# RWKV block inverse: the level update of M and its transpose becomes a product with I − X, and the PSUM evacuations swap between ScalarE and VectorE

A Trainium2 kernel in raw Bass, reviewed for correctness before it was run.

## The reference

~~~python
import jax
import jax.numpy as jnp
from jax import lax
import numpy as np
D_MODEL = 1024
BATCH = 1
SEQ = 512
DEPTH = 2
HEAD_DIM = 64
BLOCK = 128
SWA_HEADS = D_MODEL // (2 * HEAD_DIM)
SWA_KV_HEADS = SWA_HEADS // 4
SWA_GROUP = SWA_HEADS // SWA_KV_HEADS
WINDOW = 128
RWKV_HEADS = D_MODEL // (2 * HEAD_DIM)
RWKV_DIM = RWKV_HEADS * HEAD_DIM
DECAY_LORA = 64
ICLR_LORA = 64
GATE_LORA = 128
FOX_HEADS = D_MODEL // HEAD_DIM
FOX_DIM = FOX_HEADS * HEAD_DIM
D_FF = 2816
PLE_DIM = 256
N_EVEN = (DEPTH + 1) // 2
N_ODD = DEPTH // 2
NORM_EPS = 1e-6
GN_EPS = 64e-5
L2_EPS = 1e-12
SWA_Q = SWA_HEADS * HEAD_DIM
SWA_KV = SWA_KV_HEADS * HEAD_DIM
SWA_COLS = SWA_Q + 2 * SWA_KV
RWKV_COLS = 3 * RWKV_DIM + DECAY_LORA + ICLR_LORA + GATE_LORA
RWKV_SPLITS = [RWKV_DIM, 2 * RWKV_DIM, 3 * RWKV_DIM,
               3 * RWKV_DIM + DECAY_LORA, 3 * RWKV_DIM + DECAY_LORA + ICLR_LORA]
EVEN_IN = SWA_COLS + RWKV_COLS
EVEN_OUT = SWA_Q + RWKV_DIM
FOX_IN = 3 * FOX_DIM + FOX_HEADS
kernel_name = "hybrid_swa_rwkv7_fox_macaron"
def rms_norm(x, g):
    xf = x.astype(jnp.float32)
    y = xf * lax.rsqrt(jnp.mean(xf * xf, axis=-1, keepdims=True) + NORM_EPS)
    return (y * g.astype(jnp.float32)).astype(x.dtype)
def swiglu(h, w_gu, w_down):
    g, u = jnp.split(h @ w_gu, 2, axis=-1)
    return (jax.nn.silu(g) * u) @ w_down
def alibi_slopes(n):
    return 2.0 ** (-8.0 * jnp.arange(1, n + 1, dtype=jnp.float32) / n)
def sliding_window_attention(q, k, v, sinks):
    b, s = q.shape[:2]
    nb = s // BLOCK
    scale = HEAD_DIM ** -0.5
    qb = q.reshape(b, nb, BLOCK, SWA_KV_HEADS, SWA_GROUP, HEAD_DIM)
    pad = ((0, 0), (BLOCK, 0), (0, 0), (0, 0))
    kp = jnp.pad(k, pad).reshape(b, nb + 1, BLOCK, SWA_KV_HEADS, HEAD_DIM)
    vp = jnp.pad(v, pad).reshape(b, nb + 1, BLOCK, SWA_KV_HEADS, HEAD_DIM)
    kb = jnp.concatenate([kp[:, :-1], kp[:, 1:]], axis=2)
    vb = jnp.concatenate([vp[:, :-1], vp[:, 1:]], axis=2)
    logits = jnp.einsum('bnqhgd,bnkhd->bnhgqk', qb, kb).astype(jnp.float32) * scale
    qi = jnp.arange(BLOCK)[:, None]
    ki = jnp.arange(2 * BLOCK)[None, :]
    dist = qi + BLOCK - ki
    blk = jnp.arange(nb)[:, None, None]
    valid = (dist >= 0) & (dist < WINDOW) & (blk * BLOCK - BLOCK + ki >= 0)
    slopes = alibi_slopes(SWA_HEADS).reshape(SWA_KV_HEADS, SWA_GROUP)
    logits = logits - slopes[:, :, None, None] * dist.astype(jnp.float32)
    logits = jnp.where(valid[None, :, None, None], logits, -jnp.inf)
    sink = sinks.astype(jnp.float32).reshape(SWA_KV_HEADS, SWA_GROUP)[:, :, None]
    m = jnp.maximum(logits.max(axis=-1), sink)
    pr = jnp.exp(logits - m[..., None])
    denom = pr.sum(axis=-1) + jnp.exp(sink - m)
    pr = pr / denom[..., None]
    out = jnp.einsum('bnhgqk,bnkhd->bnqhgd', pr.astype(v.dtype), vb)
    return out.reshape(b, s, SWA_Q)
def rwkv7_time_mix(h, mu, w0, w2, a0, a2, g2, k_k, k_a, r_k, ln_w, ln_b):
    b, s, _ = h.shape
    f32 = jnp.float32
    shifted = jnp.pad(h[:, :-1], ((0, 0), (1, 0), (0, 0)))
    h = h + (shifted - h) * mu
    r, k, v, xw, xa, xg = jnp.split(h, RWKV_SPLITS, axis=-1)
    wlog = -jax.nn.softplus(-(w0 + jnp.tanh(xw) @ w2)) - 0.5
    a = jax.nn.sigmoid(a0 + xa @ a2)
    g = jax.nn.sigmoid(xg) @ g2
    hd = lambda t: t.astype(f32).reshape(b, s, RWKV_HEADS, HEAD_DIM)
    r, k, v, wlog, a = hd(r), hd(k), hd(v), hd(wlog), hd(a)
    kk = k * k_k.astype(f32).reshape(RWKV_HEADS, HEAD_DIM)
    kk = kk / jnp.maximum(jnp.sqrt(jnp.sum(kk * kk, axis=-1, keepdims=True)), L2_EPS)
    k = k * (1.0 + (a - 1.0) * k_a.astype(f32).reshape(RWKV_HEADS, HEAD_DIM))
    decay = jnp.exp(-jnp.exp(wlog))
    def step(state, inp):
        r_t, w_t, k_t, v_t, kk_t, a_t = inp
        s_kk = jnp.einsum('bhij,bhj->bhi', state, kk_t)
        state = (state * w_t[:, :, None, :]
                 - s_kk[..., None] * (kk_t * a_t)[:, :, None, :]
                 + v_t[..., None] * k_t[:, :, None, :])
        return state, jnp.einsum('bhij,bhj->bhi', state, r_t)
    xs = tuple(jnp.moveaxis(t, 1, 0) for t in (r, decay, k, v, kk, a))
    state0 = jnp.zeros((b, RWKV_HEADS, HEAD_DIM, HEAD_DIM), f32)
    _, y = lax.scan(step, state0, xs)
    y = jnp.moveaxis(y, 0, 1)
    mean = jnp.mean(y, axis=-1, keepdims=True)
    var = jnp.mean(jnp.square(y - mean), axis=-1, keepdims=True)
    y = ((y - mean) * lax.rsqrt(var + GN_EPS) * ln_w.astype(f32).reshape(RWKV_HEADS, HEAD_DIM)
         + ln_b.astype(f32).reshape(RWKV_HEADS, HEAD_DIM))
    y = y + jnp.sum(r * k * r_k.astype(f32), axis=-1, keepdims=True) * v
    return (y.reshape(b, s, RWKV_DIM) * g.astype(f32)).astype(h.dtype)
def forgetting_attention(q, k, v, log_f):
    b, s = q.shape[:2]
    nb = s // BLOCK
    scale = HEAD_DIM ** -0.5
    c = jnp.moveaxis(jnp.cumsum(log_f, axis=1), 1, 2)
    key_pos = jnp.arange(s)
    def one_block(n):
        start = n * BLOCK
        qb = lax.dynamic_slice_in_dim(q, start, BLOCK, axis=1)
        cq = lax.dynamic_slice_in_dim(c, start, BLOCK, axis=2)
        logits = (jnp.einsum('bqhd,bkhd->bhqk', qb, k).astype(jnp.float32) * scale
                  + cq[..., None] - c[:, :, None, :])
        qpos = start + jnp.arange(BLOCK)
        logits = jnp.where(key_pos[None, :] <= qpos[:, None], logits, -jnp.inf)
        pr = jax.nn.softmax(logits, axis=-1)
        return jnp.einsum('bhqk,bkhd->bqhd', pr.astype(v.dtype), v)
    out = lax.map(one_block, jnp.arange(nb))
    return jnp.moveaxis(out, 0, 1).reshape(b, s, FOX_DIM)
def setup_inputs(seed: int = 0) -> dict:
    key = jax.random.key(seed)
    k = jax.random.split(key, 30)
    f32 = jnp.float32
    nrm = lambda kk, shape, scale: jax.random.normal(kk, shape, f32) * scale
    gain = lambda kk, shape: 1.0 + 0.05 * jax.random.normal(kk, shape, f32)
    unif = lambda kk, shape, lo, hi: jax.random.uniform(kk, shape, f32, lo, hi)
    return {
        'x': nrm(k[0], (BATCH, SEQ, D_MODEL), 1.0),
        'p': nrm(k[1], (DEPTH, BATCH, SEQ, PLE_DIM), 1.0),
        'ffn1_norm': gain(k[2], (DEPTH, D_MODEL)),
        'ffn1_w_gu': nrm(k[3], (DEPTH, D_MODEL, 2 * D_FF), D_MODEL ** -0.5),
        'ffn1_w_down': nrm(k[4], (DEPTH, D_FF, D_MODEL), D_FF ** -0.5),
        'mix_norm': gain(k[5], (DEPTH, D_MODEL)),
        'ffn2_norm': gain(k[6], (DEPTH, D_MODEL)),
        'ffn2_w_gu': nrm(k[7], (DEPTH, D_MODEL, 2 * D_FF), D_MODEL ** -0.5),
        'ffn2_w_down': nrm(k[8], (DEPTH, D_FF, D_MODEL), D_FF ** -0.5),
        'ple_norm': gain(k[9], (DEPTH, D_MODEL)),
        'ple_w_gate': nrm(k[10], (DEPTH, D_MODEL, D_MODEL), D_MODEL ** -0.5),
        'ple_w_proj': nrm(k[11], (DEPTH, PLE_DIM, D_MODEL), 0.5 * PLE_DIM ** -0.5),
        'even_w_in': nrm(k[12], (N_EVEN, D_MODEL, EVEN_IN), D_MODEL ** -0.5),
        'even_w_out': nrm(k[13], (N_EVEN, EVEN_OUT, D_MODEL), EVEN_OUT ** -0.5),
        'swa_sinks': nrm(k[14], (N_EVEN, SWA_HEADS), 0.5),
        'rwkv_mu': unif(k[15], (N_EVEN, RWKV_COLS), 0.0, 1.0),
        'rwkv_w0': unif(k[16], (N_EVEN, RWKV_DIM), -5.0, -0.5),
        'rwkv_w2': nrm(k[17], (N_EVEN, DECAY_LORA, RWKV_DIM), 0.5 * DECAY_LORA ** -0.5),
        'rwkv_a0': nrm(k[18], (N_EVEN, RWKV_DIM), 0.1),
        'rwkv_a2': nrm(k[19], (N_EVEN, ICLR_LORA, RWKV_DIM), 0.5 * ICLR_LORA ** -0.5),
        'rwkv_g2': nrm(k[20], (N_EVEN, GATE_LORA, RWKV_DIM), GATE_LORA ** -0.5),
        'rwkv_k_k': 0.85 + nrm(k[21], (N_EVEN, RWKV_DIM), 0.05),
        'rwkv_k_a': 1.0 + nrm(k[22], (N_EVEN, RWKV_DIM), 0.05),
        'rwkv_r_k': nrm(k[23], (N_EVEN, RWKV_HEADS, HEAD_DIM), 0.1),
        'rwkv_ln_w': gain(k[24], (N_EVEN, RWKV_DIM)),
        'rwkv_ln_b': nrm(k[25], (N_EVEN, RWKV_DIM), 0.01),
        'fox_w_in': nrm(k[26], (N_ODD, D_MODEL, FOX_IN), D_MODEL ** -0.5),
        'fox_b_f': unif(k[27], (N_ODD, FOX_HEADS), 1.0, 6.0),
        'fox_w_out': nrm(k[28], (N_ODD, FOX_DIM, D_MODEL), FOX_DIM ** -0.5),
        'final_norm': gain(k[29], (D_MODEL,)),
    }
def reference(x, p, ffn1_norm, ffn1_w_gu, ffn1_w_down, mix_norm, ffn2_norm, ffn2_w_gu,
              ffn2_w_down, ple_norm, ple_w_gate, ple_w_proj, even_w_in, even_w_out,
              swa_sinks, rwkv_mu, rwkv_w0, rwkv_w2, rwkv_a0, rwkv_a2, rwkv_g2, rwkv_k_k,
              rwkv_k_a, rwkv_r_k, rwkv_ln_w, rwkv_ln_b, fox_w_in, fox_b_f, fox_w_out,
              final_norm):
    b, s, _ = x.shape
    for i in range(DEPTH):
        j = i // 2
        x = x + 0.5 * swiglu(rms_norm(x, ffn1_norm[i]), ffn1_w_gu[i], ffn1_w_down[i])
        hn = rms_norm(x, mix_norm[i])
        if i % 2 == 0:
            proj = hn @ even_w_in[j]
            qa, ka, va, hb = jnp.split(proj, [SWA_Q, SWA_Q + SWA_KV, SWA_COLS], axis=-1)
            ya = sliding_window_attention(
                qa.reshape(b, s, SWA_HEADS, HEAD_DIM),
                ka.reshape(b, s, SWA_KV_HEADS, HEAD_DIM),
                va.reshape(b, s, SWA_KV_HEADS, HEAD_DIM),
                swa_sinks[j])
            yb = rwkv7_time_mix(hb, rwkv_mu[j], rwkv_w0[j], rwkv_w2[j], rwkv_a0[j], rwkv_a2[j],
                                rwkv_g2[j], rwkv_k_k[j], rwkv_k_a[j], rwkv_r_k[j],
                                rwkv_ln_w[j], rwkv_ln_b[j])
            mixed = jnp.concatenate([ya, yb], axis=-1) @ even_w_out[j]
        else:
            proj = hn @ fox_w_in[j]
            qc, kc, vc, fz = jnp.split(proj, [FOX_DIM, 2 * FOX_DIM, 3 * FOX_DIM], axis=-1)
            log_f = jax.nn.log_sigmoid(fz.astype(jnp.float32) + fox_b_f[j].astype(jnp.float32))
            yc = forgetting_attention(
                qc.reshape(b, s, FOX_HEADS, HEAD_DIM),
                kc.reshape(b, s, FOX_HEADS, HEAD_DIM),
                vc.reshape(b, s, FOX_HEADS, HEAD_DIM),
                log_f)
            mixed = yc @ fox_w_out[j]
        x = x + mixed
        x = x + 0.5 * swiglu(rms_norm(x, ffn2_norm[i]), ffn2_w_gu[i], ffn2_w_down[i])
        gate = jax.nn.sigmoid(rms_norm(x, ple_norm[i]) @ ple_w_gate[i])
        x = x + gate * (p[i] @ ple_w_proj[i])
    return rms_norm(x, final_norm)
_drawn_inputs = setup_inputs
def setup_inputs(seed=0):
    import zlib
    import numpy as np
    out = dict(_drawn_inputs(seed))
    spreads = {}
    factors = {'ple_norm': 29.033,
     'swa_sinks': 3.969,
     'rwkv_w2': 5.012,
     'rwkv_a0': 3.945,
     'rwkv_k_k': 12.282,
     'rwkv_k_a': 2.869,
     'rwkv_ln_w': 3.059,
     'rwkv_ln_b': 8.0,
     'ffn2_norm': 2.943}
    for name, (base, spread) in spreads.items():
        noise = np.random.default_rng([zlib.crc32(name.encode()), seed]).standard_normal(out[name].shape)
        drawn = base * np.exp(spread * noise) if base else spread * noise
        out[name] = jnp.asarray(drawn.astype(out[name].dtype))
    for name, factor in factors.items():
        out[name] = (out[name] * factor).astype(out[name].dtype)
    return out
~~~

## The kernel before

This version passed the check below.

Parts that the change does not touch are left out, as marked.

~~~python
import math
from contextlib import ExitStack
import concourse.bass as bass
from concourse import mybir
F32 = mybir.dt.float32
F32R = mybir.dt.float32r
ALU = mybir.AluOpType
ACT = mybir.ActivationFunctionType
AX = mybir.AxisListType
P = 128
T = 512
DM = 1024
DT = DM // P
FF = 2816
FT = FF // P
HALVES = (12, 10)
PLE = 256
FOX_HEADS = 16
SWA_HEADS = 8
C = 64
NC = T // C
LEVELS = 6
GN_EPS = 64e-5
L2_EPS = 1e-12
KAPPA = math.exp(-0.5)
RP = 4
PAIRS = FOX_HEADS // 2
NB = T // P
MASKED = 1e30
PT = PLE // P
HD = 64
EPS = 1e-6
STAGES = ("ffn1_0", "even_0", "ffn2_0", "ple_0", "ffn1_1", "fox_1", "ffn2_1", "ple_1")
EVEN_SEMAPHORES = """
# ... lines 35 to 40 left out
RWKV_SEMAPHORES = {
# ... lines 42 to 56 left out
class Jobs:
    FIRST = 2
# ... lines 59 to 67 left out
def trunk(nc, dram, out, stages=STAGES):
    ctx = ExitStack()
    with ctx:
        def sb(name, shape, dt=F32, stack=ctx):
            return stack.enter_context(nc.sbuf_tensor(name, shape, dt))
        def sem(name):
            return ctx.enter_context(nc.semaphore(name))
# ... lines 75 to 112 left out
        VECS = sum(v.shape[0] for v in vectors) // P
# ... lines 114 to 124 left out
        def view(name, shape, dt=F32):
            with ExitStack() as s:
                if offset[0]:
                    s.enter_context(nc.sbuf_tensor("ahead_of_" + name, [P, offset[0] // 4], F32))
                t = s.enter_context(nc.sbuf_tensor(name, shape, dt))
            offset[0] += -(-4 * math.prod(shape[1:]) // 32) * 32
            return t
        SCRATCH, W, XN, Y, WORK = 0, 16, 64, 96, 128
# ... lines 133 to 214 left out
        HEADS_BY_DIM, HEADS_BY_TOKEN = [P, 2, 2, T], [P, 2, NC, C]
        HB_PAIR = 2 * (T + 8) * 4 / 1024
# ... lines 217 to 237 left out
        cum_dram = nc.dram_tensor("cum_dram", [FOX_HEADS, T], F32, kind="Internal").ap()
        bank = [ctx.enter_context(nc.psum_tensor(f"bank{b}", [P, T], F32)) for b in range(8)]
# ... lines 240 to 310 left out
        E = {name: sem(name) for name in EVEN_SEMAPHORES}
# ... lines 312 to 333 left out
        def split_hi(act, n, slot, tiles):
            if tiles:
                act.wait_ge(w_loaded[slot], loads_due(n, slot))
                nc.scalar.copy(w_hi[slot][:, 0:tiles], w_raw[slot][:, 0:tiles]).then_inc(w_hi_ready, 1)
        def split_lo(dve, n, slot, tiles):
            if tiles:
                dve.wait_ge(w_hi_ready, n + 1)
                nc.vector.tensor_tensor(w_lo[slot][:, 0:tiles], w_raw[slot][:, 0:tiles],
                                        w_hi[slot][:, 0:tiles].bitcast(F32),
                                        ALU.subtract).then_inc(w_ready, 1)
        def product(dst, slot, first, tiles, hi, lo, before=None, begin=0, end=None):
            for k in range(begin, tiles if end is None else end):
# ... lines 346 to 364 left out
        def gain_lo(dve, norm, d):
# ... lines 366 to 369 left out
            nc.vector.scalar_tensor_tensor(lo[:, ds(d)], x[:, ds(d)], gains[:, norm, ds(d)],
                                           hi[:, ds(d)].bitcast(F32), ALU.mult,
                                           ALU.subtract).then_inc(xn_ready, 1)
        def square_sum(pool, norm):
            pool.wait_ge(x_ready, DT * norm + 1)
# ... lines 375 to 448 left out
        def ffn_scalar(act, st):
# ... lines 450 to 454 left out
            for half, tiles in enumerate(HALVES):
                def up(n, j, slot, ahead):
# ... lines 457 to 460 left out
                    act.wait_ge(prod_ready, j + (h0 + 1))
                    nc.scalar.copy(h_hi[:, ds(j)], prod[:]).then_inc(h_hi_ready, 1)
                each_job(act, f"{st}up{half}", up)
                g0 += tiles
# ... lines 465 to 471 left out
        def ffn_vector(dve, st):
# ... lines 473 to 479 left out
            for half, tiles in enumerate(HALVES):
                def up(n, j, slot, ahead):
# ... lines 482 to 492 left out
                    nc.vector.tensor_tensor(h_lo[:, ds(j)], prod[:], h_hi[:, ds(j)].bitcast(F32),
                                            ALU.subtract).then_inc(h_ready, 1)
                each_job(dve, f"{st}up{half}", up)
                g0 += tiles
# ... lines 497 to 540 left out
        def ple_scalar(act, st):
            norm, m = norms[st], ple_index[st]
            for k in range(PT):
                act.wait_ge(emb_t_ready, PT * m + k + 1)
                nc.scalar.copy(emb_hi[:, k], bank[5 + k][:]).then_inc(emb_hi_ready, 1)
            root(act, norm)
            def job(n, j, slot, ahead):
# ... lines 548 to 553 left out
        def ple_vector(dve, st):
            norm, m = norms[st], ple_index[st]
            for k in range(PT):
                dve.wait_ge(emb_hi_ready, PT * m + k + 1)
                nc.vector.tensor_tensor(emb_lo[:, k], bank[5 + k][:], emb_hi[:, k].bitcast(F32),
                                        ALU.subtract).then_inc(emb_ready, 1)
            inverse(dve, norm)
            dve.wait_ge(rinv_ready, norm + 1)
# ... lines 562 to 592 left out
        def out_split_hi(act, st, j):
# ... lines 594 to 598 left out
            else:
                act.wait_ge(w_loaded[slot], loads_due(n, slot))
            nc.scalar.copy(w_hi[slot][:, out_tiles(j)], w_raw[slot][:, out_tiles(j)]).then_inc(w_hi_ready, 1)
        def out_split_lo(dve, st, j):
            n = jobs.phases[st + "out"][0] + j
            slot = n % 2
            dve.wait_ge(w_hi_ready, n + 1)
            nc.vector.tensor_tensor(w_lo[slot][:, out_tiles(j)], w_raw[slot][:, out_tiles(j)],
                                    w_hi[slot][:, out_tiles(j)].bitcast(F32), ALU.subtract).then_inc(w_ready, 1)
        OUT_BEGUN = {"even": 2 * RP - 2, "fox": PAIRS - 1}
        def out_bank_of(st, j, slot):
# ... lines 610 to 651 left out
        SWA_Q = SWA_HEADS * HD
        HB = SWA_Q + 2 * P
        RD = RP * P
        R_TILE, K_TILE, V_TILE = 0, 1, 2
        HB_TILES = [(t, 2 * h + q) for h in range(2) for t in (K_TILE, R_TILE, V_TILE) for q in range(2)]
        LORA_JOB, HB_JOB, EVEN_JOBS = 2 + RP, 4 + RP, 4 + 4 * RP
        FIRST_WINDOW, APART = 27, 22
# ... lines 659 to 763 left out
        def even_scalar(act, st):
# ... lines 765 to 800 left out
            def values_hi(a):
                act.wait_ge(E["swa_o_done"], a + 1)
                nc.scalar.copy(y_hi[:, a], bank[6][:]).then_inc(y_hi_ready, 1)
            front = rwkv_front_scalar(act, st, 0)
            parts = {"J": step, "E": exponents, "C": copy_pt, "H": values_hi, "F": lambda k: front[k](),
# ... lines 806 to 810 left out
        def even_vector(dve, st):
# ... lines 812 to 842 left out
            def lora():
                dve.wait_ge(banks_free, base + HB_JOB)
                dve.wait_ge(E["lora_zeroed"], 1)
                for t, (diff, mixed) in enumerate(((prod, act_in), (act_out, other))):
                    nc.vector.tensor_tensor(diff[:], lora_in[:, t, 0:T], lora_in[:, t, 1:T + 1],
                                            ALU.subtract).then_inc(E["lora_step"], 1)
                    dve.wait_ge(E["lora_step"], t + 1)
                    mu = rwkv["mu"] + 3 * RP + t
# ... lines 851 to 903 left out
            def values_lo(a):
                dve.wait_ge(y_hi_ready, y0 + a + 1)
                nc.vector.tensor_tensor(y_lo[:, a], bank[6][:], y_hi[:, a].bitcast(F32),
                                        ALU.subtract).then_inc(y_ready, 1)
            def mix(i):
                dve.wait_ge(E["hb_diff"], i + 1)
# ... lines 910 to 922 left out
        def even_pool(pool, st):
# ... lines 924 to 954 left out
            def shift(i):
# ... lines 956 to 959 left out
                nc.gpsimd.tensor_tensor(hb_diff[i % 4][:], hb[:, k, 0:T], hb[:, k, 1:T + 1],
                                        ALU.subtract).then_inc(E["hb_diff"], 1)
            front = rwkv_front_pool(pool, st, 0)
            parts = {"N": normalise, "S": shift, "F": lambda k: front[k]()}
# ... lines 964 to 966 left out
        def seen(e, name, h, q):
            steps = steps_of[name]
            e.wait_ge(R[name], 2 * (h * len(steps) + steps.index(name)) + q + 1)
        def level_seen(e, name, h, level, q):
            e.wait_ge(R[name], 2 * (h * (LEVELS - 1) + level - 1) + q + 1)
        def chunk_seen(e, name, h, first, c, q):
            e.wait_ge(R[name], 2 * (h * (NC - first) + c - first) + q + 1)
        MASK_T, MASK_TI, MASK_0, MASK_LT = 0, 1, 2, 3
        def by_chunk(ap):
            return ap.rearrange("p (c t) -> p c t", t=C)
        def over_chunks(ap, n=NC):
            return ap.rearrange("p (o t) -> p o t", o=1).broadcast_to([P, n, C])
        def per_chunk(ap):
            return ap.rearrange("p (c o) -> p c o", o=1).broadcast_to([P, NC, C])
        def rb(q, k):
            return bank[4 * q + k]
        def front_bank(h, q):
# ... lines 984 to 1055 left out
        def rwkv_front_scalar(act, st, h):
# ... lines 1057 to 1088 left out
            def kq_by_token():
                for q in range(2):
                    seen(act, "kq_turned", h, q)
                    nc.scalar.copy(kf0[h][:, q], by_chunk(front_bank(h, q)[:])).then_inc(R["kq_by_token"], 1)
            def k_by_token():
                for q in range(2):
                    seen(act, "k_turned", h, q)
                    nc.scalar.copy(ktok[h][:, q], by_chunk(front_bank(h, q)[:])).then_inc(R["k_by_token"], 1)
            return kk_squared, sig_w, sig_a, decay, exps, chunk_ends, kq_by_token, k_by_token
        def rwkv_front_vector(dve, st, h):
# ... lines 1099 to 1107 left out
            def k_scaling():
                for q in range(2):
                    seen(dve, "sig_a", h, q)
                    nc.vector.tensor_scalar(bk[h][:, q, 1], tmp1[:, q], 1.0, vec("k_a", h, q),
                                            ALU.subtract, ALU.mult).then_inc(R["ka"], 1)
                for q in range(2):
                    seen(dve, "ka", h, q)
# ... lines 1115 to 1202 left out
        def rwkv_tensor(pe, st):
# ... lines 1204 to 1259 left out
            def f(h):
                for q in range(2):
                    seen(pe, "ak_masked", h, q)
                    tokens_to_tokens(rb(q, 1), [(lambda j, t: akm[t, q, 0, j], lambda j, t: vtok[h][t, q, j])]
                                     ).then_inc(R["f"], 1)
            def xs(h, level):
                for q in range(2):
                    level_seen(pe, "a_level", h, level, q)
                    if level == 1:
                        seen(pe, "m0", h, q)
                    else:
                        level_seen(pe, "m", h, level - 1, q)
                    tokens_to_tokens(rb(q, 2), [(lambda j, t: a_lev[t, q, j], lambda j, t: m_x[t, q, 0, j])]
                                     ).then_inc(R["x"], 1)
            def ms(h, level):
                for q in range(2):
                    level_seen(pe, "x_copied", h, level, q)
                    if level == 1:
                        seen(pe, "mt0", h, q)
                    else:
                        level_seen(pe, "mt", h, level - 1, q)
                    if level + 1 < LEVELS:
                        tokens_to_tokens(rb(q, 3), [(lambda j, t: mt_inv[t, q, j], lambda j, t: m_x[t, q, 1, j])]
                                         ).then_inc(R["mx"], 1)
                    else:
                        pe.sem_inc(R["mx"], 1)
                    tokens_to_tokens(rb(q, 0), [(lambda j, t: m_x[t, q, 1, j], lambda j, t: mt_inv[t, q, j])]
                                     ).then_inc(R["mxt"], 1)
            def w_and_e(h):
                for q in range(2):
                    level_seen(pe, "mt", h, LEVELS - 1, q)
                    seen(pe, "f_copied", h, q)
                    if h:
# ... lines 1293 to 1295 left out
                    for half, chunks in enumerate(halves):
                        for part, src in enumerate((kf0[h], kf1[h])):
                            mm = tokens_to_tokens(rb(q, 1 + half), [(lambda j, t: mt_inv[t, q, j],
                                                                     lambda j, t: src[t, q, j])], 2, part, chunks)
                    mm.then_inc(R["we"], 1)
            def gq(h):
                for q in range(2):
                    seen(pe, "we_copied", h, q)
                    for part, src in enumerate((btok[h], am2[h])):
                        mm = tokens_to_dims((rb(q, 3), rb(q, 0)), [(lambda j, t: m_x[t, q, 0, j],
                                                                    lambda j, t: src[t, q, j])], 2, part)
                    mm.then_inc(R["gq"], 1)
            def hs(h):
                for q in range(2):
                    tokens_to_dims((rb(q, 1), rb(q, 2)),
                                   [(lambda j, t: ktok[h][t, q, j], lambda j, t: vtok[h][t, q, j]),
                                    (lambda j, t: btok[h][t, q, j], lambda j, t: m_x[t, q, 1, j])]
                                   ).then_inc(R["h"], 1)
            def yc(h):
                for q in range(2):
                    seen(pe, "gq_copied", h, q)
                    tokens_to_tokens(rb(q, 3), [(lambda j, t: akm[t, q, 1, j], lambda j, t: vtok[h][t, q, j]),
                                                (lambda j, t: am2[h][t, q, j], lambda j, t: m_x[t, q, 1, j])]
                                     ).then_inc(R["yc"], 1)
            def z(h, c):
                for q in range(2):
                    chunk_seen(pe, "state", h, 1, c, q)
                    for hh in range(2):
                        r = of_head(hh)
                        mm = nc.tensor.matmul(rb(q, 2)[r, c * C:(c + 1) * C], bk[h][r, q, 0, c * C:(c + 1) * C],
                                              am0[h][r, q, c], start=True, stop=True)
                    mm.then_inc(R["z"], 1)
# ... lines 1328 to 1392 left out
            xs(1, 1)
            yz(0, 0)
            ms(1, 1)
            xs(1, 2)
            yz(0, 1)
            ms(1, 2)
            xs(1, 3)
            g(0)
            ms(1, 3)
            xs(1, 4)
            ms(1, 4)
            y_turned(0)
            xs(1, 5)
            ms(1, 5)
            w_and_e(1)
            gq(1)
            hs(1)
            yc(1)
            for c in range(1, NC - 1):
                z(1, c)
                if c > 1:
                    out_begin(pe, st, 0, c - 2, c - 1)
            out_begin(pe, st, 0, NC - 3, OUT_BEGUN["even"])
            yz(1, 0)
            yz(1, 1)
            g(1)
            out_begin(pe, st, 1, 0, OUT_BEGUN["even"])
            y_turned(1)
        def rwkv_scalar(act, st):
            def f_copied(h):
                for q in range(2):
                    seen(act, "f", h, q)
                    nc.scalar.copy(kf1[h][:, q], by_chunk(rb(q, 1)[:])).then_inc(R["f_copied"], 1)
            def x_copied(h, level):
                for q in range(2):
                    level_seen(act, "x", h, level, q)
                    if level > 1:
                        level_seen(act, "mxt", h, level - 1, q)
                    nc.scalar.copy(m_x[:, q, 1], by_chunk(rb(q, 2)[:])).then_inc(R["x_copied"], 1)
            def we_copied(h):
                for q in range(2):
                    seen(act, "we", h, q)
                    for which, scale in ((0, 1.0), (1, -1.0)):
                        for half in range(2):
                            src = rb(q, 1 + half)[:].rearrange("p (j w t) -> p j w t", w=2, t=C)
                            mm = nc.scalar.activation(m_x[:, q, which, half * NC // 2:(half + 1) * NC // 2],
                                                      src[:, :, which], ACT.Copy, scale=scale)
                    mm.then_inc(R["we_copied"], 1)
            def h_copied(h):
                for q in range(2):
                    seen(act, "h", h, q)
                    for odd in range(2):
                        mm = nc.scalar.copy(kf0[h][:, q, odd::2],
                                            rb(q, 1 + odd)[:, 0:T // 2].rearrange("p (c t) -> p c t", t=C))
                    mm.then_inc(R["h_copied"], 1)
            def yc_copied(h):
                for q in range(2):
                    seen(act, "yc", h, q)
                    nc.scalar.copy(kf1[h][:, q], by_chunk(rb(q, 3)[:])).then_inc(R["yc_copied"], 1)
            def g_copied(h):
                for q in range(2):
                    seen(act, "g", h, q)
                    if h:
                        seen(act, "y_weighted", 0, q)
                    nc.scalar.copy(tail_g[:, q], tail_bank(h, q)[:]).then_inc(R["g_copied"], 1)
            def gn_squared(h):
                for q in range(2):
                    seen(act, "y_raw", h, q)
                    if h:
                        seen(act, "gn_summed", 0, q)
                    nc.scalar.activation(tail_sq[:, q], kf1[h][:, q].rearrange("p j t -> p (j t)"), ACT.Square
                                         ).then_inc(R["gn_squared"], 1)
            def gn_std(h):
                for q in range(2):
                    seen(act, "gn_summed", h, q)
                    if h:
                        seen(act, "gn_rinv", 0, q)
                    nc.scalar.activation(gn_dev[:, q], gn_sum[:, q], ACT.Sqrt, bias=gn_eps[:],
                                         scale=1.0 / HD).then_inc(R["gn_std"], 1)
            def y_by_halves(h):
                for q in range(2):
                    seen(act, "y_done", h, q)
                    nc.scalar.copy(y_hi[:, 2 * h + RP + q], tail_y[:, q]).then_inc(y_hi_ready, 1)
            front = rwkv_front_scalar(act, st, 1)
            front[0]()
            f_copied(0)
            front[1]()
            x_copied(0, 1)
            front[2]()
            front[3]()
            front[4]()
            front[5]()
            x_copied(0, 2)
            x_copied(0, 3)
            x_copied(0, 4)
            front[6]()
            x_copied(0, 5)
            front[7]()
            we_copied(0)
            h_copied(0)
            yc_copied(0)
            f_copied(1)
            x_copied(1, 1)
            x_copied(1, 2)
            gn_squared(0)
            x_copied(1, 3)
            g_copied(0)
            gn_std(0)
            x_copied(1, 4)
            x_copied(1, 5)
            y_by_halves(0)
            we_copied(1)
            h_copied(1)
            yc_copied(1)
            gn_squared(1)
            g_copied(1)
            gn_std(1)
            y_by_halves(1)
        def rwkv_vector(dve, st):
            y0 = DT * mixers[st]
            def split(q, banks, w):
                for odd, b in enumerate(banks):
                    yield odd, b[:, 0:NC // 2 * w * C].rearrange("p (i w t) -> p i w t", w=w, t=C)
            def ab_masked(h):
                for q in range(2):
                    seen(dve, "ab", h, q)
                    seen(dve, "masks_scaled", h, q)
                    for hh, src in split(q, (rb(q, 0), rb(q, 1)), 2):
                        for w, dst in enumerate((am0[h], am2[h])):
                            mm = nc.vector.tensor_tensor(dst[:, q, hh::2], src[:, :, w], dst[:, q, hh::2], ALU.mult)
                    mm.then_inc(R["ab_masked"], 1)
            def ak_masked(h):
                pair = masks[:, MASK_T:MASK_TI + 1].rearrange("p (o w) t -> p o w t", o=1).broadcast_to(
                    [P, NC // 2, 2, C])
                for q in range(2):
                    seen(dve, "ak", h, q)
                    if h == 0:
                        dve.wait_ge(E["hb_mixed"], 3 * RP)
                    if h:
                        seen(dve, "yc", 0, q)
                    for hh, src in split(q, (rb(q, 2), rb(q, 3)), 2):
                        mm = nc.vector.tensor_tensor(akm[:, q, :, hh::2].rearrange("p w i t -> p i w t"), src, pair,
                                                     ALU.mult)
                    mm.then_inc(R["ak_masked"], 1)
            def start_inverse(h):
                for q in range(2):
                    seen(dve, "aab", h, q)
                    if h:
                        seen(dve, "yc", 0, q)
                    nc.vector.tensor_tensor(m_x[:, q, 1], by_chunk(rb(q, 0)[:]), over_chunks(masks[:, MASK_0]),
                                            ALU.mult).then_inc(R["init"], 1)
                for q in range(2):
                    seen(dve, "init", h, q)
                    nc.vector.tensor_tensor(m_x[:, q, 0], over_chunks(eye[:]), m_x[:, q, 1], ALU.subtract
                                            ).then_inc(R["m0"], 1)
            def level_done(h, level):
                for q in range(2):
                    if level + 1 < LEVELS:
                        level_seen(dve, "mx", h, level, q)
                        nc.vector.tensor_tensor(m_x[:, q, 0], m_x[:, q, 0], by_chunk(rb(q, 3)[:]), ALU.subtract
                                                ).then_inc(R["m"], 1)
                    else:
                        dve.sem_inc(R["m"], 1)
                    level_seen(dve, "mxt", h, level, q)
                    nc.vector.tensor_tensor(mt_inv[:, q], mt_inv[:, q], by_chunk(rb(q, 0)[:]), ALU.subtract
                                            ).then_inc(R["mt"], 1)
            def gq_copied(h):
                for q in range(2):
                    seen(dve, "gq", h, q)
                    seen(dve, "diag", h, q)
                    for odd, src in split(q, (rb(q, 3), rb(q, 0)), 2):
                        def of(ap):
                            return ap.rearrange("p w (c t) -> p c w t", t=C)[:, odd::2]
                        mm = nc.vector.tensor_tensor(of(bk[h][:, q]), of(kr[h][:, q]), src, ALU.subtract)
                    mm.then_inc(R["gq_copied"], 1)
            def states(h):
                for q in range(2):
                    seen(dve, "h_copied", h, q)
                    nc.vector.memset(am0[h][:, q, 0], 0.0)
                    nc.vector.tensor_copy(am0[h][:, q, 1], kf0[h][:, q, 0]).then_inc(R["state"], 1)
                for c in range(1, NC - 1):
                    for q in range(2):
                        chunk_seen(dve, "z", h, 1, c, q) if h == 0 else dve.wait_ge(
                            R["z"], 2 * ((NC - 2) + c - 1) + q + 1)
                        nc.vector.tensor_tensor(am0[h][:, q, c + 1], rb(q, 2)[:, c * C:(c + 1) * C],
                                                kf0[h][:, q, c], ALU.add).then_inc(R["state"], 1)
            def y_raw(h, q):
                seen(dve, "yz", h, q)
                seen(dve, "yc_copied", h, q)
                for hh, src in split(q, yz_banks(h, q), 1):
                    mm = nc.vector.tensor_tensor(kf1[h][:, q, hh::2], src[:, :, 0], kf1[h][:, q, hh::2], ALU.add)
                mm.then_inc(R["y_raw"], 1)
            def bonus_gated(h):
                for q in range(2):
                    seen(dve, "g_copied", h, q)
                    nc.vector.scalar_tensor_tensor(bonus[h][q][:], bonus[h][q][:], vec("ln_b", h, q), tail_g[:, q],
                                                   ALU.add, ALU.mult).then_inc(R["bonus_gated"], 1)
            def gn_summed(h):
                for q in range(2):
                    seen(dve, "gn_squared", h, q)
                    nc.vector.tensor_reduce(gn_sum[:, q], by_chunk(tail_sq[:, q]), AX.X, ALU.add
                                            ).then_inc(R["gn_summed"], 1)
            def gn_normed(h):
                for q in range(2):
                    seen(dve, "gn_std", h, q)
                    if h:
                        seen(dve, "gn_normed", 0, q)
                    nc.vector.reciprocal(gn_inv[:, q], gn_dev[:, q]).then_inc(R["gn_rinv"], 1)
                for q in range(2):
                    seen(dve, "gn_rinv", h, q)
                    nc.vector.tensor_tensor(by_chunk(tail_n[:, q]), kf1[h][:, q], per_chunk(gn_inv[:, q]), ALU.mult
                                            ).then_inc(R["gn_normed"], 1)
            def y_weighted(h):
                for q in range(2):
                    seen(dve, "y_turned", h, q)
                    nc.vector.scalar_tensor_tensor(tail_y[:, q], tail_bank(h, q)[:], vec("ln_w", h, q), tail_g[:, q],
                                                   ALU.mult, ALU.mult).then_inc(R["y_weighted"], 1)
                for q in range(2):
                    seen(dve, "y_weighted", h, q)
                    nc.vector.tensor_tensor(tail_y[:, q], tail_y[:, q], bonus[h][q][:], ALU.add
                                            ).then_inc(R["y_done"], 1)
            def y_lows(h):
                for q in range(2):
                    dve.wait_ge(y_hi_ready, h * 2 + (y0 + RP + q + 1))
                    nc.vector.tensor_tensor(y_lo[:, 2 * h + RP + q], tail_y[:, q],
                                            y_hi[:, 2 * h + RP + q].bitcast(F32), ALU.subtract
                                            ).then_inc(y_ready, 1)
            front = rwkv_front_vector(dve, st, 1)
            ab_masked(0)
            ak_masked(0)
            start_inverse(0)
            front[0]()
            level_done(0, 1)
            front[3]()
            front[1]()
            level_done(0, 2)
            front[4]()
            front[2]()
            front[5]()
            level_done(0, 3)
            front[6]()
            front[7]()
            front[8]()
            level_done(0, 4)
            front[9]()
            front[10]()
            level_done(0, 5)
            gq_copied(0)
            states(0)
            ab_masked(1)
            ak_masked(1)
            start_inverse(1)
            y_raw(0, 0)
            level_done(1, 1)
            y_raw(0, 1)
            gn_summed(0)
            level_done(1, 2)
            bonus_gated(0)
            gn_normed(0)
            level_done(1, 3)
            level_done(1, 4)
            y_weighted(0)
            y_lows(0)
            level_done(1, 5)
            gq_copied(1)
            states(1)
            y_raw(1, 0)
            y_raw(1, 1)
            gn_summed(1)
            bonus_gated(1)
            gn_normed(1)
            y_weighted(1)
            y_lows(1)
        def rwkv_constants(pool):
            filled = [0]
            def fill(*instructions):
                for step in instructions:
                    step().then_inc(E["masks_filled"], 1)
                    filled[0] += 1
                    pool.wait_ge(E["masks_filled"], filled[0])
            def select(m, op, base, pattern, channel):
                for hh in range(2):
                    half = m[hh * HD:(hh + 1) * HD]
                    fill(lambda: nc.gpsimd.affine_select(out=half, in_=half, compare_op=op, fill=0.0,
                                                         base=base, pattern=pattern,
                                                         channel_multiplier=channel))
            fill(lambda: nc.gpsimd.memset(masks[:], 1.0), lambda: nc.gpsimd.memset(eye[:], 1.0),
                 lambda: nc.gpsimd.memset(chunk_start[:], 1.0),
                 lambda: nc.gpsimd.memset(by_chunk(chunk_start[:])[:, :, 0:1], 0.0),
                 lambda: nc.gpsimd.memset(head_ones[:], 0.0),
                 lambda: nc.gpsimd.memset(head_ones[0:HD, 0:HD], 1.0),
                 lambda: nc.gpsimd.memset(head_ones[HD:P, HD:P], 1.0),
                 lambda: nc.gpsimd.memset(gn_eps[:], GN_EPS))
            select(eye, ALU.is_equal, 0, [[-1, C]], 1)
            select(masks[:, MASK_T], ALU.is_gt, 0, [[1, C]], -1)
            select(masks[:, MASK_TI], ALU.is_ge, 0, [[1, C]], -1)
            for level in range(LEVELS):
                k = 1 << level
                blocks = C // (2 * k)
                m = masks[:, MASK_LT + level].rearrange("p (b t) -> p b t", t=2 * k)
                select(m, ALU.is_ge, 0, [[-2 * k, blocks], [0, 2 * k]], 1)
                select(m, ALU.is_ge, k - 1, [[2 * k, blocks], [0, 2 * k]], -1)
# ... lines 1695 to 1703 left out
        def rwkv_pool(pool, st):
            def start_inverse(h):
                for q in range(2):
                    seen(pool, "ab_masked", h, q)
                    if h:
                        seen(pool, "we", 0, q)
                    nc.gpsimd.tensor_tensor(mt_inv[:, q], am0[h][:, q], over_chunks(masks[:, MASK_LT]), ALU.mult
                                            ).then_inc(R["mt_masked"], 1)
                for q in range(2):
                    seen(pool, "mt_masked", h, q)
                    nc.gpsimd.tensor_tensor(mt_inv[:, q], over_chunks(eye[:]), mt_inv[:, q], ALU.subtract
                                            ).then_inc(R["mt0"], 1)
            def diag(h):
                for q in range(2):
                    seen(pool, "ab", h, q)
                    seen(pool, "ak", h, q)
                    nc.gpsimd.tensor_tensor(by_chunk(kr[h][:, q, 0]), over_chunks(eye[:]),
                                            per_chunk(chunk_end[h][:, q]), ALU.mult).then_inc(R["diag"], 1)
            def a_level(h, level):
                for q in range(2):
                    if level > 1:
                        level_seen(pool, "x", h, level - 1, q)
                    elif h:
                        level_seen(pool, "x", 0, LEVELS - 1, q)
                    nc.gpsimd.tensor_tensor(a_lev[:, q], am0[h][:, q], over_chunks(masks[:, MASK_LT + level]),
                                            ALU.mult).then_inc(R["a_level"], 1)
            front = rwkv_front_pool(pool, st, 1)
# ... lines 1731 to 1743 left out
            diag(1)
            for level in range(2, LEVELS):
                a_level(1, level)
        def unit_cols(u):
            qb = NB - 1 - u
# ... lines 1749 to 1897 left out
        def fox_scalar(act, st):
# ... lines 1899 to 1910 left out
            def values_hi(a):
                act.wait_ge(o_done, a + 1)
                nc.scalar.copy(y_hi[:, ds(a)], bank[6][:]).then_inc(y_hi_ready, 1)
            def iteration(i, project, attend, multiply, ahead_a, ahead_b):
                n = i * 2 + (base + 1)
# ... lines 1916 to 1960 left out
            A, B = 2 * DT, DT
# ... lines 1962 to 1969 left out
        def fox_vector(dve, st):
# ... lines 1971 to 1986 left out
            nc.vector.scalar_tensor_tensor(rms[g], act_in[g], 0.0, prod[g], ALU.min,
                                           ALU.subtract).then_inc(log_f_ready, 1)
            dve.wait_ge(log_f_ready, 1)
            nc.vector.memset(act_out[g], 1.0).then_inc(ones_row_ready, 1)
# ... lines 1991 to 1994 left out
            def values_lo(a):
                dve.wait_ge(y_hi_ready, a + (y0 + 1))
                nc.vector.tensor_tensor(y_lo[:, ds(a)], bank[6][:], y_hi[:, ds(a)].bitcast(F32),
                                        ALU.subtract).then_inc(y_ready, 1)
            def iteration(i, project, attend, multiply, ahead_a, ahead_b):
                n = i * 2 + (base + 1)
                a = i - 1
                slot_a = (base + 1) % 2
                def logits(u):
# ... lines 2004 to 2011 left out
                    for h in range(2):
# ... lines 2013 to 2016 left out
                        nc.vector.scalar_tensor_tensor(
                            fox_logit[:, h, at + qb * P:at + cols], bank[4 + h][:, qb * P:cols], cq[h],
                            fox_cm[:, h, qb], ALU.add, ALU.subtract).then_inc(logit_ready, 1)
                    for h in range(2):
                        dve.wait_ge(logit_ready, a * (2 * NB) + (2 * u + h + 1))
# ... lines 2022 to 2053 left out
            A, B = 2 * DT, DT
# ... lines 2055 to 2211 left out
        def _(act):
# ... lines 2213 to 2220 left out
            for d in range(1, DT, 2):
                act.wait_ge(xt_ready, d + 1)
                nc.scalar.copy(x[:, d], bank[d][:]).then_inc(x_by_scalar, 1)
                act.wait_ge(x_by_vector, d // 2 + 1)
                gain_hi(act, 0, d - 1)
# ... lines 2226 to 2312 left out
def kernel(**inputs):
# ... lines 2314 to 2319 left out
    for name, a in inputs.items():
        arrays[f"in_{name}_dram"] = a = _np.ascontiguousarray(a)
        dram[name] = nc.dram_tensor(f"in_{name}_dram", a.shape, _mybir.dt.from_np(a.dtype),
                                    kind="ExternalInput").ap()
    out = nc.dram_tensor("out_0_dram", (1, T, DM), _mybir.dt.float32, kind="ExternalOutput").ap()
# ... lines 2325 to 2328 left out
~~~

## The change

Each doubling level of the RWKV triangular inverse computed X = A·M, then M·X and its transpose, and VectorE subtracted both from M and Mᵀ. The change forms I − X while X leaves PSUM, so TensorE yields M·(I − X) and its transpose directly, which are the new M and Mᵀ. VectorE then does one subtraction per level and half (`one_less_x`). ScalarE does the two plain PSUM copies (`level_done`), and VectorE's pieces are reordered to fit the new chain.

~~~diff
--- before.py
+++ after.py
@@ -1422,14 +1422,17 @@
             def f_copied(h):
                 for q in range(2):
                     seen(act, "f", h, q)
                     nc.scalar.copy(kf1[h][:, q], by_chunk(rb(q, 1)[:])).then_inc(R["f_copied"], 1)
-            def x_copied(h, level):
-                for q in range(2):
-                    level_seen(act, "x", h, level, q)
-                    if level > 1:
-                        level_seen(act, "mxt", h, level - 1, q)
-                    nc.scalar.copy(m_x[:, q, 1], by_chunk(rb(q, 2)[:])).then_inc(R["x_copied"], 1)
+            def level_done(h, level):
+                for q in range(2):
+                    if level + 1 < LEVELS:
+                        level_seen(act, "mx", h, level, q)
+                        nc.scalar.copy(m_x[:, q, 0], by_chunk(rb(q, 3)[:])).then_inc(R["m"], 1)
+                    else:
+                        act.sem_inc(R["m"], 1)
+                    level_seen(act, "mxt", h, level, q)
+                    nc.scalar.copy(mt_inv[:, q], by_chunk(rb(q, 0)[:])).then_inc(R["mt"], 1)
             def we_copied(h):
                 for q in range(2):
                     seen(act, "we", h, q)
                     for which, scale in ((0, 1.0), (1, -1.0)):
@@ -1476,31 +1479,31 @@
             front = rwkv_front_scalar(act, st, 1)
             front[0]()
             f_copied(0)
             front[1]()
-            x_copied(0, 1)
+            level_done(0, 1)
             front[2]()
             front[3]()
             front[4]()
             front[5]()
-            x_copied(0, 2)
-            x_copied(0, 3)
-            x_copied(0, 4)
+            level_done(0, 2)
+            level_done(0, 3)
+            level_done(0, 4)
             front[6]()
-            x_copied(0, 5)
+            level_done(0, 5)
             front[7]()
             we_copied(0)
             h_copied(0)
             yc_copied(0)
             f_copied(1)
-            x_copied(1, 1)
-            x_copied(1, 2)
+            level_done(1, 1)
+            level_done(1, 2)
             gn_squared(0)
-            x_copied(1, 3)
+            level_done(1, 3)
             g_copied(0)
             gn_std(0)
-            x_copied(1, 4)
-            x_copied(1, 5)
+            level_done(1, 4)
+            level_done(1, 5)
             y_by_halves(0)
             we_copied(1)
             h_copied(1)
             yc_copied(1)
@@ -1544,19 +1547,15 @@
                 for q in range(2):
                     seen(dve, "init", h, q)
                     nc.vector.tensor_tensor(m_x[:, q, 0], over_chunks(eye[:]), m_x[:, q, 1], ALU.subtract
                                             ).then_inc(R["m0"], 1)
-            def level_done(h, level):
-                for q in range(2):
-                    if level + 1 < LEVELS:
-                        level_seen(dve, "mx", h, level, q)
-                        nc.vector.tensor_tensor(m_x[:, q, 0], m_x[:, q, 0], by_chunk(rb(q, 3)[:]), ALU.subtract
-                                                ).then_inc(R["m"], 1)
-                    else:
-                        dve.sem_inc(R["m"], 1)
-                    level_seen(dve, "mxt", h, level, q)
-                    nc.vector.tensor_tensor(mt_inv[:, q], mt_inv[:, q], by_chunk(rb(q, 0)[:]), ALU.subtract
-                                            ).then_inc(R["mt"], 1)
+            def one_less_x(h, level):
+                for q in range(2):
+                    level_seen(dve, "x", h, level, q)
+                    if level > 1:
+                        level_seen(dve, "mxt", h, level - 1, q)
+                    nc.vector.tensor_tensor(m_x[:, q, 1], over_chunks(eye[:]), by_chunk(rb(q, 2)[:]), ALU.subtract
+                                            ).then_inc(R["x_copied"], 1)
             def gq_copied(h):
                 for q in range(2):
                     seen(dve, "gq", h, q)
                     seen(dve, "diag", h, q)
@@ -1620,41 +1619,41 @@
             front = rwkv_front_vector(dve, st, 1)
             ab_masked(0)
             ak_masked(0)
             start_inverse(0)
+            one_less_x(0, 1)
             front[0]()
-            level_done(0, 1)
             front[3]()
+            one_less_x(0, 2)
             front[1]()
-            level_done(0, 2)
             front[4]()
+            one_less_x(0, 3)
             front[2]()
             front[5]()
-            level_done(0, 3)
+            one_less_x(0, 4)
             front[6]()
             front[7]()
             front[8]()
-            level_done(0, 4)
+            one_less_x(0, 5)
             front[9]()
             front[10]()
-            level_done(0, 5)
             gq_copied(0)
             states(0)
             ab_masked(1)
             ak_masked(1)
             start_inverse(1)
+            one_less_x(1, 1)
             y_raw(0, 0)
-            level_done(1, 1)
+            one_less_x(1, 2)
             y_raw(0, 1)
             gn_summed(0)
-            level_done(1, 2)
+            one_less_x(1, 3)
             bonus_gated(0)
             gn_normed(0)
-            level_done(1, 3)
-            level_done(1, 4)
+            one_less_x(1, 4)
+            one_less_x(1, 5)
             y_weighted(0)
             y_lows(0)
-            level_done(1, 5)
             gq_copied(1)
             states(1)
             y_raw(1, 0)
             y_raw(1, 1)
~~~

## The check

The check is the build for the chip, then a run in the instruction-level simulator with its race detector on. The run must end, and the outputs must be finite and agree with the reference within bounds. The ways it can end:

A. it passes
B. a data race: two accesses to the same memory (SBUF, PSUM or DRAM) that nothing orders, a PSUM bank conflict among them
C. a semaphore race: a wait that different increments can meet, or an increment or clear that is not ordered with a wait and can change what the wait sees
D. deadlock or hang: instructions wait on each other for ever, whether the build finds the cycle, the simulator stops, or the run times out
E. NaN or inf turns up in an output or on the way
F. wrong values: finite, but they differ from the reference by more than the check allows
G. a read of memory that was never written or still holds another tile's data, or an access out of bounds
H. the build refuses the kernel: no space, an operand or instruction that the hardware rules do not allow, or a check of the builder such as low-precision accumulation
I. the chip stops the program with an error

## The review, before the run

**Algebra and layout.** `ms` multiplies `mt_inv`ᵀ by `m_x[t, q, 1, j]`, which gives M(I − X). The other product is (I − X)ᵀMᵀ, its transpose. Both are complete new values, so a copy replaces the subtraction. `over_chunks(eye[:])` already met `m_x[:, q, 1]` in `start_inverse`, so the shape and half-wise layout fit. `one_less_x` has one PSUM input. `m_x` is read without a bitcast, unlike the F32R tiles, so it appears to be F32. The rounding should change little.

**`m_x[:, q, 1]`.** VectorE now writes it. At level 1 it waits for `x`, which TensorE issues after `m0`, so the scratch read in `start_inverse` is finished. Later levels wait for `mxt` of the level before, so both products have read the old value. Safe.

**`m_x[:, q, 0]` and `mt_inv`.** ScalarE writes them after `mx` and `mxt`. TensorE's reads at that level precede those increments. `xs` waits for `m`, while `ms` and `w_and_e` wait for `mt`. Safe if the counts of `m` mean what they say.

**Banks.** `rb(q, 2)` is rewritten after `x_copied`, `rb(q, 3)` after `m`, and `rb(q, 0)` after `mt`. Safe. One order that came for free is gone: `m(1,1)` and `m(1,2)` used to follow `y_raw` on VectorE. `yz(0, 1)` and `g(0)` now need their own wait on `y_raw`, and those lines are not shown. Other cross-half reuse is guarded explicitly, so this is a lesser risk.

**Counts.** `m`, `mt` and `x_copied` each still rise twice per level, ten times per `h`. Each has a single incrementing engine.

**Progress.** The order for `h` = 1 closes: `one_less_x(1, 2)` follows `y_raw(0, 0)`, whose `yz(0, 0)` sits before `ms(1, 1)`. `y_weighted(0)` after level 5 needs only `y_turned(0)`, which precedes `xs(1, 5)`. For `h` = 0, `one_less_x(0, k)` runs ahead of some `front` pieces that used to precede level k. A hidden TensorE or Pool piece before `xs(0, k)` that needs one of those would deadlock. No visible line shows one.

**Least trusted: `act.sem_inc(R["m"], 1)` at the last level.** This is a bare sequencer increment. The Trainium skill's PSUM page says a sequencer instruction waits only for earlier instructions to be dispatched, not completed.

For `h` = 1 the calls `level_done(1, 4)` and `level_done(1, 5)` are adjacent on ScalarE. The M copies of level 4 raise `m` to 17 (q = 0) and 18 (q = 1). The bare increment for level 5, q = 0 should make it 19. TensorE's `xs(1, 5)` waits for 17 and 18.

Between the q = 1 M copy and the bare increment, ScalarE waits only for `mxt(1, 4, 1)`. TensorE produces that from `x_copied` and the earlier `mt`, without waiting for `m(1, 4, 1)`. So nothing orders the copy's completion before the increment. The value 18 can be met by q = 0's copy plus the bare increment, while `m_x[:, 1, 0]` is still being written.

The former version had `y_weighted(0)` and `y_lows(0)` between the two levels. The VectorE self-wait `seen(dve, "y_weighted", h, q)` there covered the earlier M writes. For `h` = 0 only `front[6]` now stands between, with waits on `kq_turned` and two copies. Whether that orders the pair depends on hidden TensorE order.

TensorE's own `pe.sem_inc(R["mx"], 1)` stays safe, because it follows `x_copied` of level 5, hence a completed `x(5)` and completed `mx(4)`. The second bare increment on ScalarE follows `mxt(5, 0)`, hence `xs(1, 5)`, and is ordered too.

In likely timing the M copy finishes before `mxt` arrives, so the values may well come out right. A detector working from ordering should still object. It passes if the simulator holds `sem_inc` in order behind earlier ScalarE work.

A 0.33, B 0.09, C 0.41, D 0.11, E 0.01, F 0.02, G 0.01, H 0.02, I 0.00

Forecast: C.

## The result

The version failed with a semaphore race.

~~~text
SemaphoreRace: Activation (I-10625) increments semaphore 223:rwkv_m from 8 to 9 and is not ordered after PE (I-4127)'s wait for it >= 7, which can be met by Activation (I-10614) (incremented it to 7) and also by this update: on hardware the wait may pass after either.
~~~

## The repair

A later version passed the same check. Against the failing version:

~~~diff
--- before.py
+++ after.py
@@ -1422,21 +1422,21 @@
             def f_copied(h):
                 for q in range(2):
                     seen(act, "f", h, q)
                     nc.scalar.copy(kf1[h][:, q], by_chunk(rb(q, 1)[:])).then_inc(R["f_copied"], 1)
             def level_done(h, level):
                 for q in range(2):
                     if level + 1 < LEVELS:
                         level_seen(act, "mx", h, level, q)
                         nc.scalar.copy(m_x[:, q, 0], by_chunk(rb(q, 3)[:])).then_inc(R["m"], 1)
-                    else:
+                    level_seen(act, "mxt", h, level, q)
+                    if level + 1 == LEVELS:
                         act.sem_inc(R["m"], 1)
-                    level_seen(act, "mxt", h, level, q)
                     nc.scalar.copy(mt_inv[:, q], by_chunk(rb(q, 0)[:])).then_inc(R["mt"], 1)
             def we_copied(h):
                 for q in range(2):
                     seen(act, "we", h, q)
                     for which, scale in ((0, 1.0), (1, -1.0)):
                         for half in range(2):
                             src = rb(q, 1 + half)[:].rearrange("p (j w t) -> p j w t", w=2, t=C)
                             mm = nc.scalar.activation(m_x[:, q, which, half * NC // 2:(half + 1) * NC // 2],
                                                       src[:, :, which], ACT.Copy, scale=scale)
~~~

## Why

**The fault.** It is the bare increment in the new ScalarE `level_done`. At the last level no M is needed, so the `else` branch runs `act.sem_inc(R["m"], 1)` only to keep the count. For q = 0, nothing in front of it at that level makes ScalarE wait for TensorE.

**Which trip the message names.** `m` rises twice per level.

| h = 0 level | q = 0 | q = 1 |
|---|---|---|
| 1 | 1 | 2 |
| 2 | 3 | 4 |
| 3 | 5 | 6 |
| 4 | 7 | 8 |
| 5 (bare) | 9 | 10 |

"from 8 to 9" is therefore the bare increment of `level_done(0, 5)`, q = 0. The update to 7 is the M copy of `level_done(0, 4)`, q = 0. The wait for 7 is `level_seen(pe, "m", h, level - 1, q)` in `xs(0, 5)`, since 2·(0·5 + 4 − 1) + 0 + 1 = 7.

The instruction numbers agree, if each wait and each operation takes one number. After the copy I-10614 come three wait-and-copy pairs of level 4 (six steps), then two wait-and-copy pairs of `front[6]` (four steps). The increment is the eleventh step, I-10625.

**Why nothing orders it.** Between the two, ScalarE waits for `mxt(0,4,0)`, `mx(0,4,1)`, `mxt(0,4,1)` and two `kq_turned`. `ms(0, 4)` waits for `x_copied` and the earlier `mt`, not for the new `m`, so `mx` and `mxt` say nothing about whether `xs(0, 5)` has passed. The TensorE piece behind `kq_turned` is left out. The message shows that it does not supply the order either.

With `m` at 6 and both level-4 copies unfinished, the bare increment alone makes 7. TensorE then reads `m_x[t, q, 0, j]` while the copy into `m_x[:, q, 0]` may still be running. With one copy finished, the wait for 8 can be met early in the same way.

**Why the version before passed.** The same branch stood on VectorE. For `h` = 0, `front[9]()` and `front[10]()` lay between `level_done(0, 4)` and `level_done(0, 5)`. For `h` = 1, `y_weighted(0)` and `y_lows(0)` lay between. The move to ScalarE left only `front[6]()` for `h` = 0, and nothing for `h` = 1.

**The repair.** It moves `level_seen(act, "mxt", h, level, q)` ahead of the bare increment. At level 5, `mxt` comes from `ms`, which waits for `x_copied` of level 5. VectorE raises that only after waiting for `x` of level 5, which `xs` issues after its wait on `m`.

`xs` handles both halves within one call, and that call must come before `ms` of the same level. So both waits, 7 and 8, have passed before ScalarE adds 9. This is a cure, because the increment can no longer meet either wait. For `h` = 1 the same chain protects 17 and 18.

For levels 1 to 4 the instruction order is unchanged. The test `if level + 1 == LEVELS:` only restates the old `else`.

**What has nothing to do with it.** The I − X algebra, `one_less_x`, the values that the PSUM copies write and the new order of the VectorE pieces stay as they were, and the later version passed.

**Not settled.** What in `front[9]` or `front[10]` protected the former version for `h` = 0 is not visible. Whether the checker would also have objected for `h` = 1 is not shown, since the message names one case only.

## On a chip

It could do harm. The Trainium skill's page on PSUM says semaphore operations run on the sequencer, which waits only for earlier instructions to be dispatched, so TensorE could start on a partly written M and give wrong numbers with no error. By the code, five ScalarE waits lie between the q = 0 copy and the increment for `h` = 0, but only the wait for `mxt(1,4,1)` lies between the q = 1 copy and the increment for `h` = 1. How wide the window is on a chip is not known; no chip run is shown.

## The review in hindsight

The review was right in letter and cause. The deciding step was to treat `act.sem_inc(R["m"], 1)` as a bare sequencer increment, then ask whether any ScalarE wait between the M copy and it depends on that copy having finished. It answered that TensorE produces `mxt` "without waiting for `m(1, 4, 1)`", which is the missing order.

It placed the hazard too narrowly. It argued the case for `h` = 1 and the value 18, and wrote for `h` = 0: "Whether that orders the pair depends on hidden TensorE order." The tool named `h` = 0 and the wait for 7. The lines behind `kq_turned` are indeed left out, so that reserve was fair.

The first half, q = 0, was open to the same argument and was not worked out. None of `mxt(·, 4, 0)`, `mx(·, 4, 1)` and `mxt(·, 4, 1)` depends on the new M of q = 0, so for `h` = 1 nothing ordered the wait for 17 either. That was visible in `ms`.

Its remark that the second bare increment "follows `mxt(5, 0)`, hence `xs(1, 5)`, and is ordered too" is the chain the repair gives to the first one.

## What to carry to other kernels

When a count-keeping semaphore increment moves to another engine, recheck what stood before it there: the waits that ordered it may have come from unrelated neighbouring work. For each bare increment behind engine work that raises the same semaphore, list the lower thresholds still being waited for and find a wait that shows those waits have passed, or a wait or an explicit drain that shows that engine work has finished. Place the increment after that wait or drain, since a sequencer increment does not stand for completion of the engine work in front of it.
